# Layer 1 sliding-window attention: previous and current key blocks folded into one 128-wide score tile before the softmax, and split again after the transpose

A Trainium2 kernel in raw Bass, reviewed for correctness before it was run.

## The reference

~~~python
import math
import jax
import jax.numpy as jnp
from jax import lax
import numpy as np
D_MODEL = 2048
BATCH = 1
SEQ = 512
DEPTH = 2
N_EVEN = (DEPTH + 1) // 2
N_ODD = DEPTH // 2
RMS_EPS = 1e-6
DA_HEADS = 8
DA_QK_DIM = 64
DA_V_DIM = 2 * DA_QK_DIM
DA_WIDTH = DA_HEADS * DA_V_DIM
DA_QK_WIDTH = DA_HEADS * 2 * DA_QK_DIM
DA_QBLOCK = 128
GD_HEADS = 8
GD_DK = 128
GD_DV = 128
GD_WIDTH = GD_HEADS * GD_DV
GD_QKV = 2 * GD_HEADS * GD_DK + GD_WIDTH
GD_CONV = 4
GD_CHUNK = 64
EVEN_MIX = DA_WIDTH + GD_WIDTH
EV_A_END = 2 * DA_QK_WIDTH + 2 * DA_WIDTH
EV_SPLITS = (DA_QK_WIDTH, 2 * DA_QK_WIDTH, 2 * DA_QK_WIDTH + DA_WIDTH, EV_A_END, EV_A_END + GD_QKV, EV_A_END + GD_QKV + GD_WIDTH, EV_A_END + GD_QKV + GD_WIDTH + GD_HEADS)
EVEN_IN = EV_A_END + GD_QKV + GD_WIDTH + 2 * GD_HEADS
SW_HEADS = 32
SW_KV_HEADS = 4
SW_GROUP = SW_HEADS // SW_KV_HEADS
SW_HEAD_DIM = 64
SW_WIDTH = SW_HEADS * SW_HEAD_DIM
SW_KV_WIDTH = SW_KV_HEADS * SW_HEAD_DIM
SW_WINDOW = 128
ODD_SPLITS = (SW_WIDTH, SW_WIDTH + SW_KV_WIDTH, SW_WIDTH + 2 * SW_KV_WIDTH)
ODD_IN = 2 * SW_WIDTH + 2 * SW_KV_WIDTH
kernel_name = 'hybrid_diffattn_gdn_swa_adaln'
def rms_norm(x, w):
    xf = x.astype(jnp.float32)
    y = xf * lax.rsqrt(jnp.mean(xf * xf, axis=-1, keepdims=True) + RMS_EPS)
    return (y * w.astype(jnp.float32)).astype(x.dtype)
def l2_normalize(x):
    xf = x.astype(jnp.float32)
    return (xf * lax.rsqrt(jnp.sum(xf * xf, axis=-1, keepdims=True) + RMS_EPS)).astype(x.dtype)
def alibi_slopes(n):
    return 2.0 ** (-8.0 * jnp.arange(1, n + 1, dtype=jnp.float32) / n)
def causal_depthwise_conv(x, w):
    k_size, ch = w.shape
    return lax.conv_general_dilated(x, w[:, None, :].astype(x.dtype), window_strides=(1,), padding=[(k_size - 1, 0)], dimension_numbers=('NWC', 'WIO', 'NWC'), feature_group_count=ch)
def differential_attention(q, k, v, lam, lam_init, subln_w):
    b, t, h = q.shape[:3]
    scale = DA_QK_DIM ** -0.5
    slopes = alibi_slopes(h)[:, None, None, None]
    outs = []
    for blk in range(t // DA_QBLOCK):
        q0 = blk * DA_QBLOCK
        q1 = q0 + DA_QBLOCK
        dist = (jnp.arange(q0, q1)[:, None] - jnp.arange(q1)[None, :]).astype(jnp.float32)
        s = jnp.einsum('bqhmd,bkhmd->bhmqk', q[:, q0:q1], k[:, :q1]).astype(jnp.float32) * scale
        s = jnp.where(dist >= 0, s - slopes * dist, -jnp.inf)
        p = jax.nn.softmax(s, axis=-1)
        a = p[:, :, 0] - lam * p[:, :, 1]
        outs.append(jnp.einsum('bhqk,bkhd->bqhd', a.astype(v.dtype), v[:, :q1]))
    o = jnp.concatenate(outs, axis=1)
    o = rms_norm(o, subln_w) * (1.0 - lam_init)
    return o.reshape(b, t, h * DA_V_DIM)
def gated_delta_rule(q, k, v, g, beta):
    b, t, h, dk = q.shape
    dv = v.shape[-1]
    cs = GD_CHUNK
    n = t // cs
    f32 = jnp.float32
    def chunks(xs):
        xs = xs.astype(f32).reshape(b, n, cs, h, *xs.shape[3:])
        return jnp.moveaxis(xs, (1, 3), (0, 2))
    qc, kc, vc = chunks(q), chunks(k), chunks(v)
    gc = jnp.cumsum(chunks(g), axis=-1)
    bc = chunks(beta)
    idx = jnp.arange(cs)
    tril = idx[:, None] >= idx[None, :]
    strict = idx[:, None] > idx[None, :]
    decay = jnp.exp(jnp.where(tril, gc[..., :, None] - gc[..., None, :], -jnp.inf))
    kk = jnp.einsum('nbhid,nbhjd->nbhij', kc, kc)
    m_low = jnp.where(strict, bc[..., :, None] * kk * decay, 0.0)
    rhs = jnp.concatenate([bc[..., None] * vc, bc[..., None] * kc * jnp.exp(gc)[..., None]], axis=-1)
    sol = lax.linalg.triangular_solve(m_low + jnp.eye(cs, dtype=f32), rhs, left_side=True, lower=True, unit_diagonal=True)
    u, w = sol[..., :dv], sol[..., dv:]
    qk = jnp.where(tril, jnp.einsum('nbhid,nbhjd->nbhij', qc, kc) * decay, 0.0)
    def step(state, inp):
        q_i, k_i, u_i, w_i, g_i, qk_i = inp
        v_new = u_i - jnp.einsum('bhcd,bhde->bhce', w_i, state)
        o_i = jnp.einsum('bhcd,bhde->bhce', q_i * jnp.exp(g_i)[..., None], state) + jnp.einsum('bhij,bhje->bhie', qk_i, v_new)
        g_last = g_i[..., -1]
        state = state * jnp.exp(g_last)[..., None, None] + jnp.einsum('bhcd,bhce->bhde', k_i * jnp.exp(g_last[..., None] - g_i)[..., None], v_new)
        return state, o_i
    s0 = jnp.zeros((b, h, dk, dv), f32)
    _, o = lax.scan(step, s0, (qc, kc, u, w, gc, qk))
    return jnp.moveaxis(o, (0, 2), (1, 3)).reshape(b, t, h, dv)
def sliding_window_attention(q, k, v, sinks):
    b, t, hkv, grp, d = q.shape
    w = SW_WINDOW
    nb = t // w
    scale = d ** -0.5
    def band(xs):
        xb = xs.reshape(b, nb, w, hkv, d)
        prev = jnp.pad(xb, ((0, 0), (1, 0), (0, 0), (0, 0), (0, 0)))[:, :-1]
        return jnp.concatenate([prev, xb], axis=2)
    kb, vb = band(k), band(v)
    s = jnp.einsum('bnqhgd,bnkhd->bnhgqk', q.reshape(b, nb, w, hkv, grp, d), kb).astype(jnp.float32) * scale
    dist = jnp.arange(w)[:, None] + w - jnp.arange(2 * w)[None, :]
    key_abs = jnp.arange(nb)[:, None, None] * w + jnp.arange(2 * w)[None, None, :] - w
    valid = (dist >= 0) & (dist < w) & (key_abs >= 0)
    slopes = alibi_slopes(hkv * grp).reshape(hkv, grp)[:, :, None, None]
    s = jnp.where(valid[None, :, None, None], s - slopes * dist.astype(jnp.float32), -jnp.inf)
    sink = sinks.astype(jnp.float32).reshape(hkv, grp)[:, :, None, None]
    m = jnp.maximum(jnp.max(s, axis=-1, keepdims=True), sink)
    p = jnp.exp(s - m)
    p = p / (jnp.sum(p, axis=-1, keepdims=True) + jnp.exp(sink - m))
    o = jnp.einsum('bnhgqk,bnkhd->bnqhgd', p.astype(v.dtype), vb)
    return o.reshape(b, t, hkv * grp * d)
def even_mixer(h, w_in, w_out, lam_q1, lam_k1, lam_q2, lam_k2, diff_norm, conv_w, a_log, dt_bias, delta_norm, lam_init):
    b, t, _ = h.shape
    f32 = jnp.float32
    proj = h @ w_in
    a_q, a_k, a_v, a_z, b_qkv, b_z, b_beta, b_a = jnp.split(proj, EV_SPLITS, axis=-1)
    lam = jnp.exp(jnp.sum(lam_q1.astype(f32) * lam_k1.astype(f32))) - jnp.exp(jnp.sum(lam_q2.astype(f32) * lam_k2.astype(f32))) + lam_init
    o_a = differential_attention(a_q.reshape(b, t, DA_HEADS, 2, DA_QK_DIM), a_k.reshape(b, t, DA_HEADS, 2, DA_QK_DIM), a_v.reshape(b, t, DA_HEADS, DA_V_DIM), lam, lam_init, diff_norm)
    qkv = jax.nn.silu(causal_depthwise_conv(b_qkv, conv_w))
    g_q, g_k, g_v = jnp.split(qkv, (GD_HEADS * GD_DK, 2 * GD_HEADS * GD_DK), axis=-1)
    g_q = l2_normalize(g_q.reshape(b, t, GD_HEADS, GD_DK)) * (GD_DK ** -0.5)
    g_k = l2_normalize(g_k.reshape(b, t, GD_HEADS, GD_DK))
    g_v = g_v.reshape(b, t, GD_HEADS, GD_DV)
    beta = jax.nn.sigmoid(b_beta.astype(f32))
    g = -jnp.exp(a_log.astype(f32)) * jax.nn.softplus(b_a.astype(f32) + dt_bias.astype(f32))
    o_b = gated_delta_rule(g_q, g_k, g_v, g, beta).astype(h.dtype)
    o_b = rms_norm(o_b, delta_norm).reshape(b, t, GD_WIDTH)
    y = jnp.concatenate([o_a * jax.nn.silu(a_z), o_b * jax.nn.silu(b_z)], axis=-1)
    return y @ w_out
def odd_mixer(h, w_in, w_out, sinks):
    b, t, _ = h.shape
    proj = h @ w_in
    q, k, v, z = jnp.split(proj, ODD_SPLITS, axis=-1)
    o = sliding_window_attention(q.reshape(b, t, SW_KV_HEADS, SW_GROUP, SW_HEAD_DIM), k.reshape(b, t, SW_KV_HEADS, SW_HEAD_DIM), v.reshape(b, t, SW_KV_HEADS, SW_HEAD_DIM), sinks)
    return (o * jax.nn.silu(z)) @ w_out
def setup_inputs(seed: int = 0) -> dict:
    key = jax.random.key(seed)
    ks = jax.random.split(key, 21)
    f32 = jnp.float32
    d = D_MODEL
    def nrm(k, shape, s):
        return jax.random.normal(k, shape, f32) * s
    dt = jnp.exp(jax.random.uniform(ks[14], (N_EVEN, GD_HEADS), f32, math.log(1e-3), math.log(1e-1)))
    return {
        'x': nrm(ks[0], (BATCH, SEQ, d), 1.0),
        'c': nrm(ks[1], (BATCH, d), 1.0),
        'norm_w': 1.0 + nrm(ks[2], (DEPTH, d), 0.02),
        'ada_w': nrm(ks[3], (DEPTH, d, 3 * d), 0.5 * d ** -0.5),
        'ada_b': nrm(ks[4], (DEPTH, 3 * d), 0.02),
        'ev_w_in': nrm(ks[5], (N_EVEN, d, EVEN_IN), d ** -0.5),
        'ev_w_out': nrm(ks[6], (N_EVEN, EVEN_MIX, d), EVEN_MIX ** -0.5),
        'ev_lam_q1': nrm(ks[7], (N_EVEN, DA_QK_DIM), 0.1),
        'ev_lam_k1': nrm(ks[8], (N_EVEN, DA_QK_DIM), 0.1),
        'ev_lam_q2': nrm(ks[9], (N_EVEN, DA_QK_DIM), 0.1),
        'ev_lam_k2': nrm(ks[10], (N_EVEN, DA_QK_DIM), 0.1),
        'ev_diff_norm': 1.0 + nrm(ks[11], (N_EVEN, DA_V_DIM), 0.02),
        'ev_conv_w': nrm(ks[12], (N_EVEN, GD_CONV, GD_QKV), GD_CONV ** -0.5),
        'ev_A_log': jnp.log(jax.random.uniform(ks[13], (N_EVEN, GD_HEADS), f32, 1.0, 16.0)),
        'ev_dt_bias': dt + jnp.log(-jnp.expm1(-dt)),
        'ev_delta_norm': 1.0 + nrm(ks[15], (N_EVEN, GD_DV), 0.02),
        'od_w_in': nrm(ks[16], (N_ODD, d, ODD_IN), d ** -0.5),
        'od_w_out': nrm(ks[17], (N_ODD, SW_WIDTH, d), SW_WIDTH ** -0.5),
        'od_sinks': nrm(ks[18], (N_ODD, SW_HEADS), 0.5),
        'final_norm_w': 1.0 + nrm(ks[19], (d,), 0.02),
    }
def reference(x, c, norm_w, ada_w, ada_b, ev_w_in, ev_w_out, ev_lam_q1, ev_lam_k1, ev_lam_q2, ev_lam_k2, ev_diff_norm, ev_conv_w, ev_A_log, ev_dt_bias, ev_delta_norm, od_w_in, od_w_out, od_sinks, final_norm_w):
    cond = jax.nn.silu(c)
    for layer in range(DEPTH):
        mod = cond @ ada_w[layer] + ada_b[layer]
        shift, scale, gate = jnp.split(mod[:, None, :], 3, axis=-1)
        h = rms_norm(x, norm_w[layer]) * (1.0 + scale) + shift
        i = layer // 2
        if layer % 2 == 0:
            lam_init = 0.8 - 0.6 * math.exp(-0.3 * layer)
            y = even_mixer(h, ev_w_in[i], ev_w_out[i], ev_lam_q1[i], ev_lam_k1[i], ev_lam_q2[i], ev_lam_k2[i], ev_diff_norm[i], ev_conv_w[i], ev_A_log[i], ev_dt_bias[i], ev_delta_norm[i], lam_init)
        else:
            y = odd_mixer(h, od_w_in[i], od_w_out[i], od_sinks[i])
        x = x + gate * y
    return rms_norm(x, final_norm_w)
_drawn_inputs = setup_inputs
def setup_inputs(seed=0):
    import zlib
    import numpy as np
    out = dict(_drawn_inputs(seed))
    spreads = {}
    factors = {'norm_w': 8.0,
     'ada_b': 3.316,
     'ev_lam_q1': 64.0,
     'ev_lam_k1': 64.0,
     'ev_lam_q2': 8.0,
     'ev_lam_k2': 8.0,
     'ev_diff_norm': 8.0,
     'ev_A_log': 3.03,
     'ev_delta_norm': 8.0,
     'od_sinks': 64.0,
     'final_norm_w': 8.382}
    for name, (base, spread) in spreads.items():
        noise = np.random.default_rng([zlib.crc32(name.encode()), seed]).standard_normal(out[name].shape)
        drawn = base * np.exp(spread * noise) if base else spread * noise
        out[name] = jnp.asarray(drawn.astype(out[name].dtype))
    for name, factor in factors.items():
        out[name] = (out[name] * factor).astype(out[name].dtype)
    return out
~~~

## The kernel before

This version passed the check below.

Parts that the change does not touch are left out, as marked.

~~~python
from contextlib import ExitStack
import numpy as np
import concourse.bass as bass
from concourse import mybir
F32 = mybir.dt.float32
F32R = mybir.dt.float32r
ALU = mybir.AluOpType
ACT = mybir.ActivationFunctionType
AX = mybir.AxisListType.X
P = 128
D = 2048
T = 512
KC = D // P
TT = T // P
CS = 64
EPS = 1e-6
LAM_INIT = 0.2
BIG = 1e30
NH0 = 8
NC0 = 8
SEC0 = [5, 4, 6, 7, 0, 1, 2, 3]
NG1 = 4
GH = 8
SLOTS = 8
CONST_PARTS = [("ident", 128), ("ones", 128), ("tri", 128), ("lev", 5 * 32), ("neg", 128),
# ... lines 26 to 30 left out
CONST_W = _n
PARAM_PARTS = [("cols", 66), ("conv_w", 96), ("ada_b", 96), ("dtb", 8), ("alog", 8), ("sink", 32)]
# ... lines 33 to 36 left out
PARAM_W = _n
def constants():
# ... lines 39 to 50 left out
    c["id32"] = (i == j)
    c["quad"] = (p[:, None] // 32 % 2) == np.arange(2)[None, :]
    dist = p[:, None] + (T - P) - np.arange(T)[None, :]
    c["dist0"] = np.where(dist >= 0, dist, BIG)
    c["slope0"] = np.broadcast_to(2.0 ** (-8.0 * np.arange(1, 9) / 8), (P, 8))
    c["slope1"] = np.broadcast_to(2.0 ** (-8.0 * np.arange(1, 33) / 32), (P, 32))
    c["part"] = np.broadcast_to(np.repeat([1.0, 1.0 / P], 32), (P, 64))
    c["spread"] = np.broadcast_to(p[:, None] % 32 == 0, (P, P))
    c["nbias"] = np.stack([np.repeat([4 * EPS, 4 * EPS, EPS, 0.0], 32), np.repeat([0.0, -0.5 * np.log(P), 0.0, 0.0], 32)], axis=1)
    c["sel"] = (p[:, None] % 64) == 32 * np.arange(2)[None, :]
    first = np.concatenate([np.asarray(c[name], np.float32) for name, _ in CONST_PARTS], axis=1)
    w = np.arange(256)[None, :]
    d1 = p[:, None] + P - w
    band = np.where((d1 >= 0) & (d1 < P), d1, BIG)
    block0 = np.where((d1 >= 0) & (d1 < P) & (w >= P), d1, BIG)
    second = np.concatenate([block0, band, band, band], axis=1).astype(np.float32)
    sums = np.concatenate([np.asarray(c[name], np.float32) for name in ("upto", "after", "even")], axis=1)
    return np.ascontiguousarray(first), np.ascontiguousarray(second), np.ascontiguousarray(sums)
def build(nc, t, debug=None):
    ctx = ExitStack()
    with ctx:
        def sb(name, shape, dt=F32, where=ctx):
            return where.enter_context(nc.sbuf_tensor(name, shape, dt))
        def sem(name):
            return ctx.enter_context(nc.semaphore(name))
        mov_hi = sb("mov_hi", [P, KC * T], F32R)
        mov_lo = sb("mov_lo", [P, KC * T], F32R)
        res = sb("res", [P, KC * T])
        w_raw = [sb(f"w_raw{i}", [P, KC * P]) for i in range(2)]
        w_hi = [sb(f"w_hi{i}", [P, KC * P], F32R) for i in range(2)]
        w_lo = [sb(f"w_lo{i}", [P, KC * P], F32R) for i in range(2)]
        const = sb("const", [P, CONST_W])
        ADA_W = 512
# ... lines 84 to 100 left out
        egl = sb("egl", [P, 4, 8])
        def con(name, rows=slice(0, P)):
            a, w = CONST_AT[name]
            return const[rows, a:a + w]
# ... lines 105 to 133 left out
        XX = sb("XX", [P, 2, P], where=l0)
        X64 = sb("X64", [CS, 4 * CS], where=l0)
        bU = sb("bU", [P, T], where=l0)
        WT = sb("WT", [P, 4, P], where=l0)
        qg = sb("qg", [P, T], where=l0)
        S = sb("S", [P, P], where=l0)
        vnew = sb("vnew", [P, P], where=l0)
        aq = sb("aq", [P, T], where=l0)
        ak = sb("ak", [P, T], where=l0)
        vtok = sb("vtok", [P, TT, P], where=l0)
        pa = [sb(f"pa{i}", [P, T], where=l0) for i in range(2)]
        AT = sb("AT", [P, 10 * P], where=l0)
        stat = sb("stat", [P, 16], where=l0)
        tA = qg
        MT = AT[:, 0:4 * CS].rearrange("p (t c) -> p t c", t=4)
        CT, MD = [AT[:, a:a + P].rearrange("p (t c) -> p t c", t=4) for a in (4 * CS, 4 * CS + P)]
        Y = AT[:, 8 * CS:8 * CS + P]
        YA = AT[:, 12 * CS:16 * CS]
        dec = pa[0][:].rearrange("p (t c) -> p t c", t=4)
        XT2 = dec
        MO = tmpQ[:, 0:4 * CS].rearrange("p (t c) -> p t c", t=4)
        l0.close()
        l1 = ExitStack()
        dist1 = sb("dist1", [P, 4 * 256], where=l1)
        kcur = sb("kcur", [P, P + T], where=l1)
        vall = sb("vall", [P, TT, 256], where=l1)
        kv_f = sb("kv_f", [P, T], where=l1)
        vcur = sb("vcur", [P, TT, 64], where=l1)
        st1 = [sb(f"st1{i}", [P, 17], where=l1) for i in range(2)]
        u1 = sb("u1", [P, T], where=l1)
        between = ExitStack()
        xr = [sb(f"xr{i}", [P, T], where=between) for i in range(2)]
        osq = [sb(f"osq{i}", [P, T], where=between) for i in range(2)]
        sqa0 = sb("sqa0", [P, T], where=between)
        rstd1 = sb("rstd1", [P, T], where=between)
        h1 = [sb(f"h1{i}", [P, T], where=between) for i in range(2)]
        between.close()
        q1 = sb("q1", [P, 4 * T], where=l1)
        pr = [sb(f"pr{i}", [P, 1024], where=l1) for i in range(2)]
        prT = [sb(f"prT{i}", [P, 1024], where=l1) for i in range(2)]
        l1.close()
        fin = ExitStack()
        xr2 = [sb(f"xr2{i}", [P, T], where=fin) for i in range(2)]
        osq2 = [sb(f"osq2{i}", [P, T], where=fin) for i in range(2)]
        sqa1 = sb("sqa1", [P, T], where=fin)
        rs2 = [sb(f"rs2{i}", [P, T], where=fin) for i in range(2)]
        fin.close()
        psum = ctx.enter_context(nc.psum_tensor("psum", [P, 8, 512], F32))
        bank = [psum[:, i, :] for i in range(8)]
        PJ = bank[0:2]
        SA0, SA1, TR, OA, GO, GW = bank[2:8]
        x_spill = nc.dram_tensor("x_spill", [KC, P, T], F32).ap()
        k_spill = nc.dram_tensor("k_spill", [256, T], F32).ap()
        g_spill = nc.dram_tensor("g_spill", [NH0, T], F32).ap()
# ... lines 188 to 287 left out
        oss_ok = sem("oss_ok")
        acc_ok = sem("acc_ok")
        in_kv = sem("in_kv")
        k_out = sem("k_out")
        kvf_ok = sem("kvf_ok")
        half_ok = sem("half_ok")
        vup_ok = sem("vup_ok")
        vall_ok = sem("vall_ok")
        vcur_ok = sem("vcur_ok")
        q1_ok = sem("q1_ok")
        th1_ok = sem("th1_ok")
        z1_ok = sem("z1_ok")
        s1_ok = sem("s1_ok")
        t1_ok = sem("t1_ok")
        m1_ok = sem("m1_ok")
        p1_ok = sem("p1_ok")
        r1_ok = sem("r1_ok")
        tr1_ok = sem("tr1_ok")
        ev1_ok = sem("ev1_ok")
        pv1_ok = sem("pv1_ok")
        y1_ok = sem("y1_ok")
        fsc_ok = sem("fsc_ok")
        frs_ok = [sem(f"frs_ok{i}") for i in range(2)]
        fo_ok = sem("fo_ok")
        po_ok = sem("po_ok")
        stored = sem("stored")
        def wait(eng, s, v):
            if v > 0:
                eng.wait_ge(s, v)
        class Chain:
            def __init__(self, eng, s):
# ... lines 319 to 323 left out
        N_POOL = 5
        ADA_AT = [32 + 4 * b for b in (0, 1, 2, 3, 8, 9, 10, 11, 4, 5, 6, 7, 12, 13, 14, 15)]
        B_OUT0, B_L1 = NH0, NH0 + 4
        OUT_D, OUT_P = [(5, 7), (7, 9), (9, 11), (11, 13), (13, 14), (14, 15), (15, 16)], [(0, 1), (1, 2), (2, 3), (3, 4), (4, 5)]
        N_BA, N_L0, N_OUT0, N_KV, N_L1, N_OUT1 = 0, 1, 65, 81, 85, 117
        N_END = 133
# ... lines 330 to 335 left out
        R = [slice(0, 64), slice(64, 128)]
        Q = [slice(32 * q, 32 * q + 32) for q in range(4)]
        WSUB, WDN, LAMA, LAMB, LEPS, LAM, NBIAS = 0, 1, 2, 3, 4, 5, 24
        C_NORM, C_FIN, C_DIFF, C_DELTA = 16, 48, 64, 65
        LATE = [k for k in range(KC) if k % NH0 < NH0 - 1] + [KC - 1, NH0 - 1]
        DA_S, DA_C, DA_T = (0, 5, 8, 13), (4, 7, 12, 15), (5, 8, 13, 18)
        SCAN = ((60, 62), (64, 66), (67, 69), (70, 72))
# ... lines 343 to 357 left out
        def _(sp):
# ... lines 359 to 361 left out
            def load_w(it, m, n0):
                wait(sp, w_lo_ok, it * (4 * m) + 4 * (n0 - 1))
                sp.dma_start(w_raw[w_ring(n0)][:], w_pack[bass.ds(it * m + n0, 1), :, :].rearrange("a p c -> (a p) c"))\
                    .then_inc(in_w[w_ring(n0)], 16)
            def first_ada(r, kk):
                wait(sp, ada_p_used, r * KC + (kk - 7))
                sp.dma_start(ada_p[kk % 8], ada_first[bass.ds(r * KC + kk, 1), :, :].rearrange("a p c -> (a p) c"))\
                    .then_inc(in_ada_p[kk % 8], 16)
# ... lines 370 to 388 left out
            def ada_pair(n):
                wait(sp, ada_used, 2 * n - 2)
                sp.dma_start(ada_t[:, n % 2 * 2 * ADA_W:(n % 2 + 1) * 2 * ADA_W], ada_late[n]).then_inc(in_ada[n % 2], 16)
            def head_loads(h):
                for c in range(NC0):
# ... lines 394 to 400 left out
                    if c == 5 and h < NH0 - 1:
                        sp.wait_ge(qg_ok, h + 1)
                        sp.dma_start(gB[:], g_spill[h + 1:h + 2, :].to_broadcast([P, T])).then_inc(in_g, 16)
            for h in range(NH0):
                head_loads(h)
            def out_loads(i, n0, nxt, xr_, base, last, ahead=0):
                for c in range(2):
                    wait(sp, res_ok, i * 2 + (base + c - 1))
                    n = 2 * i + c
                    sp.dma_start(xr_[c][:], x_spill[n] if base else t["x_t"][n // 4, :, n % 4 * T:n % 4 * T + T])\
# ... lines 411 to 433 left out
            for c in range(1, 3):
                load_w(0, 0, N_KV + c + 1)
            sp.dma_start(dist1[:], t["consts1"]).then_inc(in_kv, 16)
            load_w(0, 0, N_L1)
            for c in range(2):
# ... lines 439 to 442 left out
            def group_loads(g):
                for c in range(1, 9):
                    if c == 2:
                        wait(sp, s1_ok, g * GH)
                        for r in range(2):
                            sp.dma_start(kcur[R[r], P:P + T],
# ... lines 449 to 472 left out
        def _(pe):
# ... lines 474 to 494 left out
            AR = [GO, GW]
# ... lines 496 to 502 left out
            def ada_columns(r):
                pe.wait_ge(ada_row_ok, r + 1)
                wait(pe, ada_col_out, r)
                for j in range(4):
                    o = 2 * (4 * r + j)
# ... lines 508 to 661 left out
            def scan_b(h, c):
                cc = slice(c * P, c * P + P)
                if c == 0:
                    wait(pe, gy_ok, h)
                pe.wait_ge(vn_ok, h * 4 + c + 1)
                mm(GO[:, cc], S[:], qg[:, cc], start=True, stop=False)
# ... lines 668 to 677 left out
            def scores(h, b):
# ... lines 679 to 684 left out
                E = P * (b + 1)
# ... lines 686 to 704 left out
            def ada_stage(b, out):
                pe.wait_ge(ada_used, 16 * (b + 1))
                wait(pe, ada_out, b)
                for j in range(4):
                    ins = mm(out[:, j:j + 1], ada_acc[:, j * P:j * P + P], ones[:, 0:1], start=True, stop=True)
# ... lines 710 to 770 left out
            def row_sums(stage, osq_):
# ... lines 772 to 775 left out
                pe.wait_ge(osq_ok, KC * (stage + 1))
                mm(TR, ones, osq_[1][:], start=False, stop=True).then_inc(oss_ok, 1)
            def out_chunks(i, n0, base, first, last, osq_):
                for c in range(2):
# ... lines 780 to 798 left out
                for s in (SLOTS - 2, SLOTS - 1):
                    proj_slot(N_KV + c, 0, 0, s, first=2 * KC)
            for c in (2, 3):
                for s in range(SLOTS):
                    proj_slot(N_KV + c, 0, 0, s, (kvf_ok, c - 1))
            pe.wait_ge(kvf_ok, 3)
            for i in range(TT):
                ins = nc.tensor.transpose(GO[:, i * P:i * P + P], kv_f[:, i * P:i * P + P], ident)
            ins.then_inc(vup_ok, 1)
            def v_second():
                pe.wait_ge(kvf_ok, 4)
                pe.wait_ge(vall_ok, 1)
                for i in range(TT):
                    ins = nc.tensor.transpose(GO[:, i * P:i * P + P], kv_f[:, i * P:i * P + P], ident)
                ins.then_inc(vup_ok, 1)
            tr1 = lambda n: psum[:, 4 + n // 2, (n % 2) * 256:(n % 2) * 256 + 256]
            def scores1(g, w, hf):
                if w == 0 and hf == 0:
                    pe.wait_ge(in_kv, g * 32 + 48)
                if hf == 0:
                    pe.wait_ge(q1_ok, g * 4 + w + 1)
                wait(pe, t1_ok, 16 * g + 4 * w + 2 * hf)
                for n in (2 * hf, 2 * hf + 1):
                    for r in range(2):
                        ins = mm((SA0, SA1)[r][:, n % 2 * 256:n % 2 * 256 + 256], q1[R[r], w * T + n * P:w * T + n * P + P],
                                 kcur[R[r], n * P:n * P + 256], start=True, stop=True)
                ins.then_inc(s1_ok, 1)
            def turn1(g, u):
                pe.wait_ge(r1_ok, g * GH + u + 1)
                if u > 0 or g > 0:
                    pe.wait_ge(ev1_ok, g * GH + u)
                for n in range(4):
                    for j in range(2):
                        if n == 0 and j == 0:
                            continue
                        ins = nc.tensor.transpose(tr1(n)[:, j * P:j * P + P],
                                                  pr[u % 2][:, n * 256 + j * P:n * 256 + j * P + P], ident)
                ins.then_inc(tr1_ok, 1)
            def values1(g, w):
                if w == 0:
                    pe.wait_ge(vcur_ok, g + 1)
                pe.wait_ge(ev1_ok, g * GH + 2 * w + 2)
                if w > 0 or g > 0:
                    pe.wait_ge(y1_ok, g * 4 + w)
                for n in range(4):
                    for j in range(2):
                        if n == 0 and j == 0:
                            continue
                        for r in range(2):
                            ins = mm(GO[R[r], n * P:n * P + P], vcur[:, n - 1 + j, :],
                                     prT[r][:, n * 256 + j * P:n * 256 + j * P + P],
                                     start=(j == 0 or n == 0), stop=(j == 1))
                ins.then_inc(pv1_ok, 1)
            def group_stages(g):
                st = {}
                for w in range(4):
                    st.setdefault(L1_T[g][w][0], []).append(lambda w=w: turn1(g, 2 * w))
                    st.setdefault(L1_T[g][w][1], []).append(lambda w=w: turn1(g, 2 * w + 1))
                    st.setdefault(L1_V[g][w], []).append(lambda w=w: values1(g, w))
                    st.setdefault(16 * w + 9, []).append(lambda w=w: scores1(g, w, 0))
                    st.setdefault(16 * w + 11, []).append(lambda w=w: scores1(g, w, 1))
                st[59].append(lambda: ada_stage(B_L1 + g, GW))
                return st
            def group(g, before=None):
                st = merged(group_stages(g), group_stages(before) if before is not None else {66: [v_second]})
                for s in range(8 * SLOTS):
# ... lines 865 to 896 left out
        def _(act):
            f = nc.scalar.activation
            step = Chain(act, a_step)
            def split_hi(n0, m, it, q):
                r = w_ring(n0)
                if q == 0:
                    act.wait_ge(in_w[r], half(it, m, n0) * 16 + 16)
                    wait(act, proj, it * m + (n0 - 1))
                c = slice(q * 4 * P, q * 4 * P + 4 * P)
                f(w_hi[r][:, c], w_raw[r][:, c], ACT.Copy).then_inc(w_hi_ok, 1)
            act.wait_ge(in_par, 32)
            f(silu_c[:], cols[:, 0:KC], ACT.Tanh, scale=0.5).then_inc(tanh_c, 1)
# ... lines 909 to 918 left out
            def affine(k, A, B, buf, base):
                act.wait_ge(hn_ok, base + k + 1)
                step(f(buf, buf, ACT.Identity, scale=A, bias=B))
                f(mov_hi[:, k * T:k * T + T], buf, ACT.Copy).then_inc(hi_ok, 1)
            act.wait_ge(ss_k, 1)
            rstd(rstd0[:], TR, 1.0 / D).then_inc(rstd_ok, 1)
            act.wait_ge(gsteps, 1)
            f(small[:, 8:10], small[:, 8:10], ACT.Exp)
            f(small[:, 16:24], alog, ACT.Exp).then_inc(gsteps_a, 1)
            for r in range(4):
                act.wait_ge(ada_p_used, KC * (r + 1))
                wait(act, ada_col, r)
                f(ada_row[:], (GO, GW)[r % 2], ACT.Copy).then_inc(ada_row_ok, 1)
                if r == 0:
                    for n in (N_BA, N_L0):
# ... lines 934 to 938 left out
            act.wait_ge(proj, 1)
            f(ba_f[:], PJ[0], ACT.Copy).then_inc(ba_sb, 1)
            def gates_a():
                act.wait_ge(gsteps, 2)
# ... lines 943 to 945 left out
            def gates_b():
                act.wait_ge(gsteps, 3)
                for j, dst in ((1, c_kg), (2, c_kd)):
                    f(dst[:].rearrange("p t h -> p (t h)"), OA[:, 32 * j:32 * j + 32], ACT.Exp)
                f(egl[:].rearrange("p t h -> p (t h)"), OA[:, 96:128], ACT.Exp).then_inc(gsteps_a, 1)
            def to_raw(h, i):
                c = (0, 1, 2, 6)[i]
                n0 = N_L0 + c
                act.wait_ge(proj, h * 8 + (n0 + 1))
                if i > 0:
                    act.wait_ge(conv_ok, h * 3 + i)
                f(raw[:, 3:3 + T], PJ[w_ring(n0)], ACT.Copy).then_inc(raw_in, 1)
            def conv_tanh(h, i):
                act.wait_ge(conv_ok, h * 3 + i + 1)
# ... lines 960 to 970 left out
            def aqk_out(h, i):
                n0 = N_L0 + 4 + i
                act.wait_ge(proj, h * 8 + (n0 + 1))
                f((aq, ak)[i][:], PJ[w_ring(n0)], ACT.Copy, scale=(0.125, 1.0)[i]).then_inc(aqk_ok, 1)
            def decays(h):
                act.wait_ge(dT_ok, h + 1)
                f(pa[0][:], pa[0][:], ACT.Exp).then_inc(dec_ok, 1)
                for i in range(TT):
                    rows = (GW if h == 0 else gB)[:, i * P:i * P + P]
                    ins = f(gB[:, i * P:i * P + P], rows, ACT.Exp, bias=first_sum[:, i, h:h + 1])
                ins.then_inc(egc_ok, 1)
            def v_copy(h):
                act.wait_ge(vtr_ok, h + 1)
                f(cv[:], TR, ACT.Copy).then_inc(vt_ok, 1)
            def y_copy(h, l):
                act.wait_ge(y_ok, h * 5 + l)
                if l < 5:
                    f(Y, SA0[:, 0:P], ACT.Copy).then_inc(yev_ok[l], 1)
                else:
                    f(Y[Q[1], :], SA0[Q[1], 0:P], ACT.Copy)
                    f(Y[Q[3], :], SA0[Q[3], 0:P], ACT.Copy).then_inc(yev_ok[l], 1)
            def across_copy(h):
                act.wait_ge(off_ok[0], h + 1)
                f(YA[R[1], :], SA0[R[1], 0:256], ACT.Copy).then_inc(off_ok[1], 1)
            def w_copy(h):
                act.wait_ge(W_ok, h + 1)
                f(WT[:], tile4(SA1), ACT.Copy).then_inc(wt_ok, 1)
            def vtok_copy(h):
                act.wait_ge(avt_ok, h + 1)
                f(vtok[:], tile4(TR), ACT.Copy).then_inc(vtok_ok, 1)
            def exps(h, b):
                E = P * (b + 1)
# ... lines 1003 to 1006 left out
            def turn_copy(h, b):
                act.wait_ge(at_ok, h * 4 + b + 1)
                a = b * (b + 1) // 2 * P
                f(AT[:, a:a + (b + 1) * P], TR[:, 0:(b + 1) * P], ACT.Copy).then_inc(ATev_ok, 1)
            def rule_square(h):
                act.wait_ge(so_ok, h * 4 + 4)
                f(tA[:], GO, ACT.Square).then_inc(gsq_ok, 1)
            def att_square(h):
                act.wait_ge(pv_ok, h + 1)
                f(pa[1][:], OA, ACT.Square).then_inc(dsq_ok, 1)
            def all_rstd(before, h):
                rows = slice(0 if h is not None else 64, P if before is not None else 64)
                nc.scalar.preload_act_table_set("natural_log_exp_and_others")
                act.wait_ge(sums_ok, (before + 1 if h is None else h) + 1)
                step(f(tmpK[rows, :], SA0[rows, :], ACT.Ln, bias=small[rows, NBIAS:NBIAS + 1]))
                f(tmpK[rows, :], tmpK[rows, :], ACT.Exp, scale=-0.5, bias=con("nbias", rows)[:, 1:2]).then_inc(rn_ok, 1)
            def spread_copies(before, idx):
                act.wait_ge(spread_ok, idx + 1)
                f(pa[1][:], GW, ACT.Copy).then_inc(drn_ok, 1)
                f(tA[:], TR, ACT.Copy).then_inc(grn_ok, 1)
            def tail_stages(h):
                st = {}
# ... lines 1029 to 1067 left out
            def split_y(j):
                k = LATE[j]
                act.wait_ge(gy_ok if k >= NH0 else dy_ok, k % NH0 + 1)
                f(mov_hi[:, k * T:k * T + T], res[:, k * T:k * T + T], ACT.Copy).then_inc(hi_ok, 1)
            for s in range(max(tail) + 1):
                for g in tail.get(s, []):
# ... lines 1074 to 1100 left out
            act.wait_ge(oss_ok, 1)
            rstd(rstd1[:], TR, 1.0 / D).then_inc(rstd_ok, 1)
            for k in range(KC):
                affine(k, modA[:, KC + k:KC + k + 1], mod[:, 48 + k:48 + k + 1], (h1 + osq)[k % 4][:], KC)
            for c in range(4):
# ... lines 1106 to 1110 left out
                if c == 3:
                    act.wait_ge(vup_ok, 1)
                f(kv_f[:], PJ[w_ring(N_KV + c)], ACT.Copy).then_inc(kvf_ok, 1)
            def z1_tanh(g, w):
                n0 = N_L1 + 2 * w + 1
                act.wait_ge(proj, g * 8 + (n0 + 1))
                if w > 0 or g > 0:
                    act.wait_ge(z1_ok, g * 4 + w)
                f(u1[:], PJ[w_ring(n0)], ACT.Tanh, scale=0.5).then_inc(th1_ok, 1)
            def q1_copy(g, w):
                n0 = N_L1 + 2 * w
                act.wait_ge(proj, g * 8 + (n0 + 1))
                f(q1[:, w * T:w * T + T], PJ[w_ring(n0)], ACT.Copy, scale=0.125).then_inc(q1_ok, 1)
            def exps1(g, u):
                act.wait_ge(m1_ok, g * GH + u + 1)
                for n in range(4):
                    f(pr[u % 2][:, n * 256:n * 256 + 256], pr[u % 2][:, n * 256:n * 256 + 256], ACT.Exp,
                      scale=-1.0, bias=st1[u % 2][:, n:n + 1], accum_out=st1[u % 2][:, 4 + n:5 + n])
                f(st1[u % 2][:, 8:12], st1[u % 2][:, 0:4], ACT.Exp, bias=st1[u % 2][:, 16:17]).then_inc(p1_ok, 1)
            def turn1_copy(g, u):
                act.wait_ge(tr1_ok, g * GH + u + 1)
                if u >= 2 or g > 0:
                    act.wait_ge(pv1_ok, g * 4 + u // 2)
                f(prT[u % 2][:, P:1024], psum[:, 4:6, :].rearrange("p a c -> p (a c)")[:, P:1024], ACT.Copy)\
                    .then_inc(ev1_ok, 1)
            def group_stages(g):
                st = {}
                for w in range(4):
                    st.setdefault(16 * w + 12, []).append(lambda w=w: exps1(g, 2 * w))
                    st.setdefault(16 * w + 14, []).append(lambda w=w: exps1(g, 2 * w + 1))
                    st.setdefault(L1_T[g][w][0], []).append(lambda w=w: turn1_copy(g, 2 * w))
                    st.setdefault(L1_T[g][w][1], []).append(lambda w=w: turn1_copy(g, 2 * w + 1))
                return st
            def group(g, before=None):
                st = merged(group_stages(g), group_stages(before) if before is not None else {})
                for s in range(8 * SLOTS):
                    if s % SLOTS == 0 and s > 0:
                        (z1_tanh if s // SLOTS % 2 == 0 else q1_copy)(g, (s // SLOTS - 1) // 2)
                    if g == NG1 - 1 and s == 8 * SLOTS - 2:
                        act.wait_ge(half_ok, 1)
                        split_y1(range(0, 2))
                    for h in st.get(s, []):
                        h()
                    if s % 2 == 0:
                        split_hi(N_L1 + s // SLOTS + 1, 8, g, s % SLOTS // 2)
                if g == NG1 - 1:
                    split_y1(range(2, 4))
                z1_tanh(g, 3)
            def split_y1(ks):
                for k in ks:
                    act.wait_ge(y1_ok, k + 1)
                    f(mov_hi[:, k * T:k * T + T], res[:, k * T:k * T + T], ACT.Copy).then_inc(hi_ok, 1)
            group(0)
            for g in range(1, NG1):
# ... lines 1165 to 1185 left out
            step(f(rs2[0][:], TR, ACT.Ln, scale=1.0 / D, bias=EPS))
            f(GO, rs2[0][:], ACT.Exp, scale=-0.5).then_inc(frs_ok[0], 1)
            f(rs2[1][:], rs2[0][:], ACT.Exp, scale=-0.5).then_inc(frs_ok[1], 1)
        @block.vector
        def _(dve):
            V = nc.vector
# ... lines 1192 to 1211 left out
            def ada_next(b, kk):
# ... lines 1213 to 1215 left out
                else:
                    wait(dve, ada_sum, b)
                ada_tile(kk)
            def ada_finish(b, out):
# ... lines 1220 to 1222 left out
            def norm_split(buf, rs, base, chunks):
                for k in range(chunks.start, chunks.stop + 2):
# ... lines 1225 to 1228 left out
                    if k >= chunks.start + 2:
                        j = k - 2
                        dve.wait_ge(hi_ok, base + j + 1)
                        V.tensor_tensor(mov_lo[:, j * T:j * T + T], buf[j % 4][:], mov_hi[:, j * T:j * T + T].bitcast(F32),
                                        ALU.subtract).then_inc(lo_ok, 1)
            for k in range(1, KC):
                dve.wait_ge(sq_ok, k + 1)
# ... lines 1236 to 1291 left out
            def gates_c():
                dve.wait_ge(gsum, 1)
                flat = lambda ap: ap[:].rearrange("p t h -> p (t h)")
                V.tensor_copy(flat(gc), OA[:, 0:32])
                V.tensor_copy(kd[0:NH0, :], TR[0:NH0, :]).then_inc(grow_ok, 1)
                V.tensor_copy(flat(first_sum), OA[:, 128:160]).then_inc(gsteps, 1)
            def gates_d():
                V.tensor_scalar(hbeta[:], beta[:], 0.5, None, ALU.mult)
# ... lines 1300 to 1329 left out
            def spread_g(h):
                V.tensor_copy(tile4(gB[:]), head_col(gate_g, h).to_broadcast([P, 4, P])).then_inc(gB_ok, 1)
            def norm_mul(h):
                dve.wait_ge(spread_ok, h + 1)
                for dst, n in ((ck, SA0), (cq, SA1)):
                    V.tensor_tensor(dst[:], dst[:], n, ALU.mult).then_inc(qkn_ok, 1)
            def decay_exponents(h):
# ... lines 1337 to 1341 left out
                step(V.tensor_tensor(dec, tile4(GW if h == 0 else gB[:]), head_col(gc, h).to_broadcast([P, 4, P]), ALU.subtract))
                V.tensor_tensor(dec, dec, con("neg").unsqueeze(1).to_broadcast([P, 4, P]), ALU.add).then_inc(dT_ok, 1)
            def q_decay(h):
                dve.wait_ge(egc_ok, h + 1)
# ... lines 1346 to 1363 left out
            def corner_beta(h):
                dve.wait_ge(kk_out, 2 * h + 2)
                V.tensor_tensor(MO[R[0]], MO[R[0]], head_col(beta, h)[R[0]].to_broadcast([64, 4, 64]), ALU.mult).then_inc(mo_ok, 1)
            def k_scaled(h, i):
                dve.wait_ge(ktr_ok, h + 1)
# ... lines 1369 to 1372 left out
            X_, XT_ = XX[:, 0, :], XX[:, 1, :]
# ... lines 1374 to 1381 left out
            def inverse_level(h, l):
# ... lines 1383 to 1400 left out
                else:
                    for r in range(2):
                        V.tensor_scalar(XT2[Q[2 * r], :, 64 * r + 32:64 * r + 64], tile4(SA1[Q[2 * r], P:2 * P]), -1.0, None, ALU.mult)
                    V.tensor_scalar(tile4(X64[:])[Q[1], :, 0:32], tile4(SA1[Q[1], 0:P]), -1.0, None, ALU.mult).then_inc(xfin_ok, 1)
            def across(h):
                dve.wait_ge(off_ok[2], h + 1)
                V.tensor_scalar(XT2[R[0], :, 64:128], tile4(SA1[R[0], 0:256]), -1.0, None, ALU.mult).then_inc(off_ok[3], 1)
            def u_scaled(h):
                dve.wait_ge(U_ok, h + 1)
                V.tensor_tensor(tile4(bU[:]), tile4(SA0), head_col(hbeta, h).to_broadcast([P, 4, P]), ALU.mult).then_inc(bU_ok, 1)
                V.memset(S[:], 0.0).then_inc(S_ok, 1)
            def new_values(h, c):
# ... lines 1413 to 1426 left out
            def biased(h, b):
                E = P * (b + 1)
                for m, src in ((0, SA0), (1, SA1)):
# ... lines 1430 to 1432 left out
                    V.scalar_tensor_tensor(out=pa[m][:, 0:E], in0=con("dist0")[:, T - E:T],
                                           scalar=con("slope0")[:, bass.ds(h, 1)], in1=src[:, 0:E],
                                           op0=ALU.mult, op1=ALU.subtract).then_inc(da_t, 1)
                for m in range(2):
                    dve.wait_ge(da_t, h * 8 + (2 * b + m + 1))
                    V.tensor_reduce(stat[:, m:m + 1], pa[m][:, 0:E], AX, ALU.min).then_inc(da_m, 1)
            def combine(h, b):
                E = P * (b + 1)
# ... lines 1441 to 1496 left out
            def split_y(j):
                k = LATE[j]
                dve.wait_ge(hi_ok, KC + j + 1)
                V.tensor_tensor(mov_lo[:, k * T:k * T + T], res[:, k * T:k * T + T],
                                mov_hi[:, k * T:k * T + T].bitcast(F32), ALU.subtract).then_inc(lo_ok, 1)
            for s in range(max(tail) + 1):
                for g in tail.get(s, []):
# ... lines 1504 to 1552 left out
                for q in range(4):
                    split_lo(N_KV + c + 1, 0, 0, q)
            dve.wait_ge(vup_ok, 1)
            V.tensor_copy(vall[:, :, 0:P], tile4(GO)).then_inc(vall_ok, 1)
            dve.wait_ge(spilled, 16 * 16)
            def v_second():
                dve.wait_ge(vup_ok, 2)
                step(V.tensor_copy(vall[:, :, P:2 * P], tile4(GO)))
            def z1_silu(g, c):
                dve.wait_ge(th1_ok, g * 4 + c + 1)
                V.scalar_tensor_tensor(out=res[:, bass.ds(g * (4 * T) + c * T, T)], in0=u1[:], scalar=1.0,
                                       in1=PJ[w_ring(N_L1 + 2 * c + 1)], op0=ALU.add, op1=ALU.mult).then_inc(z1_ok, 1)
            blk = lambda ap: ap.rearrange("p (n c) -> p n c", n=4)
            def biased1(g, w, hf):
                dve.wait_ge(s1_ok, 8 * g + 2 * w + hf + 1)
                if hf == 0:
                    wait(dve, tr1_ok, GH * g + 2 * w)
                for r in range(2):
                    V.scalar_tensor_tensor(out=pr[r][:, hf * 512:hf * 512 + 512], in0=dist1[:, hf * 512:hf * 512 + 512],
                                           scalar=con("slope1")[:, g * GH + 2 * w + r:g * GH + 2 * w + r + 1],
                                           in1=(SA0, SA1)[r], op0=ALU.mult, op1=ALU.subtract).then_inc(t1_ok, 1)
            def maxima1(g, w, r):
                u, s_ = g * GH + 2 * w + r, st1[r]
                dve.wait_ge(t1_ok, 16 * g + 4 * w + 3 + r)
                step(V.tensor_reduce(s_[:, 0:4], blk(pr[r][:]), AX, ALU.min))
                V.tensor_copy(s_[:, 16:17], sink[:, u:u + 1])
                V.tensor_scalar(s_[:, 0:4], s_[:, 0:4], nsink[:, u:u + 1], None, ALU.min).then_inc(m1_ok, 1)
            def normalize1(g, u):
                s_ = st1[u % 2]
                dve.wait_ge(p1_ok, g * GH + u + 1)
                step(V.tensor_tensor(s_[:, 4:8], s_[:, 4:8], s_[:, 8:12], ALU.add))
                step(V.reciprocal(s_[:, 12:16], s_[:, 4:8]))
                V.tensor_tensor(blk(pr[u % 2][:]), blk(pr[u % 2][:]),
                                s_[:, 12:16].unsqueeze(2).to_broadcast([P, 4, 256]), ALU.mult).then_inc(r1_ok, 1)
            def gated1(g, w):
                dve.wait_ge(pv1_ok, g * 4 + w + 1)
                dve.wait_ge(z1_ok, g * 4 + w + 1)
                y = res[:, bass.ds(g * (4 * T) + w * T, T)]
                V.scalar_tensor_tensor(out=y, in0=GO, scalar=0.5, in1=y, op0=ALU.mult, op1=ALU.mult).then_inc(y1_ok, 1)
            def v_group(g):
                V.tensor_copy(vcur[:], vall[:, :, bass.ds(g * 64, 64)]).then_inc(vcur_ok, 1)
            def group_stages(g):
                st = {14: [lambda: v_group(g)]}
                for w in range(4):
                    st.setdefault(L1_V[g][w], []).append(lambda w=w: gated1(g, w))
                    st.setdefault(16 * w + 9, []).append(lambda w=w: biased1(g, w, 0))
                    st.setdefault(16 * w + 11, []).append(lambda w=w: biased1(g, w, 1))
                    st.setdefault(16 * w + 12, []).append(lambda w=w: maxima1(g, w, 0))
                    st.setdefault(16 * w + 13, []).append(lambda w=w: maxima1(g, w, 1))
                    st.setdefault(16 * w + 15, []).append(lambda w=w: normalize1(g, 2 * w))
                    st.setdefault(16 * w + 16, []).append(lambda w=w: normalize1(g, 2 * w + 1))
                st[61] = st.get(61, []) + [lambda: ada_finish(B_L1 + g, GW)]
                return st
            def group(g, before=None):
                st = merged(group_stages(g), group_stages(before) if before is not None else {66: [v_second]})
                for s in range(8 * SLOTS):
                    if s % (2 * SLOTS) == 0 and s > 0:
                        z1_silu(g, s // (2 * SLOTS) - 1)
                    for h in st.get(s, []):
                        h()
# ... lines 1613 to 1619 left out
            def split_y1(ks):
                for k in ks:
                    dve.wait_ge(hi_ok, 3 * KC + k + 1)
                    V.tensor_tensor(mov_lo[:, k * T:k * T + T], res[:, k * T:k * T + T],
                                    mov_hi[:, k * T:k * T + T].bitcast(F32), ALU.subtract).then_inc(lo_ok, 1)
            group(0)
            for g in range(1, NG1):
# ... lines 1627 to 1676 left out
def kernel(**inputs):
# ... lines 1678 to 1685 left out
    t = {name: nc.dram_tensor(f"in_{name}", list(a.shape), F32, kind="ExternalInput").ap() for name, a in arrays.items()}
    t["out"] = nc.dram_tensor("out_0", [D, T], F32, kind="ExternalOutput").ap()
# ... lines 1688 to 1691 left out
~~~

## The change

With a window of 128 and blocks of 128, each (query, key column) pair is valid in exactly one of the previous and the current key block. The change takes the elementwise minimum of the two biased negative scores, so maxima, exponentials and normalisation handle 4×128 columns per head instead of 4×256, and transposes 4×128 instead of 7×128. After the transpose, two 0/1 triangular masks appended to `consts1` separate the probabilities into a previous-block part and a current-block part for the value matmuls. The PSUM evacuation moves from the scalar to the vector engine, and transposes alternate between banks `TR` and `OA` for double buffering.

~~~diff
--- before.py
+++ after.py
@@ -62,9 +62,9 @@
     w = np.arange(256)[None, :]
     d1 = p[:, None] + P - w
     band = np.where((d1 >= 0) & (d1 < P), d1, BIG)
     block0 = np.where((d1 >= 0) & (d1 < P) & (w >= P), d1, BIG)
-    second = np.concatenate([block0, band, band, band], axis=1).astype(np.float32)
+    second = np.concatenate([block0, band, band, band, p[:, None] > p[None, :], p[:, None] <= p[None, :]], axis=1).astype(np.float32)
     sums = np.concatenate([np.asarray(c[name], np.float32) for name in ("upto", "after", "even")], axis=1)
     return np.ascontiguousarray(first), np.ascontiguousarray(second), np.ascontiguousarray(sums)
 def build(nc, t, debug=None):
     ctx = ExitStack()
@@ -153,9 +153,9 @@
         XT2 = dec
         MO = tmpQ[:, 0:4 * CS].rearrange("p (t c) -> p t c", t=4)
         l0.close()
         l1 = ExitStack()
-        dist1 = sb("dist1", [P, 4 * 256], where=l1)
+        dist1 = sb("dist1", [P, 4 * 256 + 2 * P], where=l1)
         kcur = sb("kcur", [P, P + T], where=l1)
         vall = sb("vall", [P, TT, 256], where=l1)
         kv_f = sb("kv_f", [P, T], where=l1)
         vcur = sb("vcur", [P, TT, 64], where=l1)
@@ -168,9 +168,10 @@
         rstd1 = sb("rstd1", [P, T], where=between)
         h1 = [sb(f"h1{i}", [P, T], where=between) for i in range(2)]
         between.close()
         q1 = sb("q1", [P, 4 * T], where=l1)
-        pr = [sb(f"pr{i}", [P, 1024], where=l1) for i in range(2)]
+        both = [sb(f"both{i}", [P, T], where=l1) for i in range(2)]
+        pr = [sb(f"pr{i}", [P, T], where=l1) for i in range(2)]
         prT = [sb(f"prT{i}", [P, 1024], where=l1) for i in range(2)]
         l1.close()
         fin = ExitStack()
         xr2 = [sb(f"xr2{i}", [P, T], where=fin) for i in range(2)]
@@ -299,8 +300,9 @@
         z1_ok = sem("z1_ok")
         s1_ok = sem("s1_ok")
         t1_ok = sem("t1_ok")
         m1_ok = sem("m1_ok")
+        mn1_ok = sem("mn1_ok")
         p1_ok = sem("p1_ok")
         r1_ok = sem("r1_ok")
         tr1_ok = sem("tr1_ok")
         ev1_ok = sem("ev1_ok")
@@ -810,9 +812,8 @@
                 pe.wait_ge(vall_ok, 1)
                 for i in range(TT):
                     ins = nc.tensor.transpose(GO[:, i * P:i * P + P], kv_f[:, i * P:i * P + P], ident)
                 ins.then_inc(vup_ok, 1)
-            tr1 = lambda n: psum[:, 4 + n // 2, (n % 2) * 256:(n % 2) * 256 + 256]
             def scores1(g, w, hf):
                 if w == 0 and hf == 0:
                     pe.wait_ge(in_kv, g * 32 + 48)
                 if hf == 0:
@@ -824,16 +825,11 @@
                                  kcur[R[r], n * P:n * P + 256], start=True, stop=True)
                 ins.then_inc(s1_ok, 1)
             def turn1(g, u):
                 pe.wait_ge(r1_ok, g * GH + u + 1)
-                if u > 0 or g > 0:
-                    pe.wait_ge(ev1_ok, g * GH + u)
+                wait(pe, ev1_ok, g * GH + u - 1)
                 for n in range(4):
-                    for j in range(2):
-                        if n == 0 and j == 0:
-                            continue
-                        ins = nc.tensor.transpose(tr1(n)[:, j * P:j * P + P],
-                                                  pr[u % 2][:, n * 256 + j * P:n * 256 + j * P + P], ident)
+                    ins = nc.tensor.transpose((TR, OA)[u % 2][:, n * P:n * P + P], pr[u % 2][:, n * P:n * P + P], ident)
                 ins.then_inc(tr1_ok, 1)
             def values1(g, w):
                 if w == 0:
                     pe.wait_ge(vcur_ok, g + 1)
@@ -845,9 +841,9 @@
                         if n == 0 and j == 0:
                             continue
                         for r in range(2):
                             ins = mm(GO[R[r], n * P:n * P + P], vcur[:, n - 1 + j, :],
-                                     prT[r][:, n * 256 + j * P:n * 256 + j * P + P],
+                                     prT[r][:, j * T + n * P:j * T + n * P + P],
                                      start=(j == 0 or n == 0), stop=(j == 1))
                 ins.then_inc(pv1_ok, 1)
             def group_stages(g):
                 st = {}
@@ -1123,24 +1119,16 @@
                 f(q1[:, w * T:w * T + T], PJ[w_ring(n0)], ACT.Copy, scale=0.125).then_inc(q1_ok, 1)
             def exps1(g, u):
                 act.wait_ge(m1_ok, g * GH + u + 1)
                 for n in range(4):
-                    f(pr[u % 2][:, n * 256:n * 256 + 256], pr[u % 2][:, n * 256:n * 256 + 256], ACT.Exp,
+                    f(pr[u % 2][:, n * P:n * P + P], pr[u % 2][:, n * P:n * P + P], ACT.Exp,
                       scale=-1.0, bias=st1[u % 2][:, n:n + 1], accum_out=st1[u % 2][:, 4 + n:5 + n])
                 f(st1[u % 2][:, 8:12], st1[u % 2][:, 0:4], ACT.Exp, bias=st1[u % 2][:, 16:17]).then_inc(p1_ok, 1)
-            def turn1_copy(g, u):
-                act.wait_ge(tr1_ok, g * GH + u + 1)
-                if u >= 2 or g > 0:
-                    act.wait_ge(pv1_ok, g * 4 + u // 2)
-                f(prT[u % 2][:, P:1024], psum[:, 4:6, :].rearrange("p a c -> p (a c)")[:, P:1024], ACT.Copy)\
-                    .then_inc(ev1_ok, 1)
             def group_stages(g):
                 st = {}
                 for w in range(4):
                     st.setdefault(16 * w + 12, []).append(lambda w=w: exps1(g, 2 * w))
                     st.setdefault(16 * w + 14, []).append(lambda w=w: exps1(g, 2 * w + 1))
-                    st.setdefault(L1_T[g][w][0], []).append(lambda w=w: turn1_copy(g, 2 * w))
-                    st.setdefault(L1_T[g][w][1], []).append(lambda w=w: turn1_copy(g, 2 * w + 1))
                 return st
             def group(g, before=None):
                 st = merged(group_stages(g), group_stages(before) if before is not None else {})
                 for s in range(8 * SLOTS):
@@ -1564,17 +1552,30 @@
                                        in1=PJ[w_ring(N_L1 + 2 * c + 1)], op0=ALU.add, op1=ALU.mult).then_inc(z1_ok, 1)
             blk = lambda ap: ap.rearrange("p (n c) -> p n c", n=4)
             def biased1(g, w, hf):
                 dve.wait_ge(s1_ok, 8 * g + 2 * w + hf + 1)
+                for r in range(2):
+                    V.scalar_tensor_tensor(out=both[r][:], in0=dist1[:, hf * 512:hf * 512 + 512],
+                                           scalar=con("slope1")[:, g * GH + 2 * w + r:g * GH + 2 * w + r + 1],
+                                           in1=(SA0, SA1)[r], op0=ALU.mult, op1=ALU.subtract).then_inc(t1_ok, 1)
                 if hf == 0:
                     wait(dve, tr1_ok, GH * g + 2 * w)
                 for r in range(2):
-                    V.scalar_tensor_tensor(out=pr[r][:, hf * 512:hf * 512 + 512], in0=dist1[:, hf * 512:hf * 512 + 512],
-                                           scalar=con("slope1")[:, g * GH + 2 * w + r:g * GH + 2 * w + r + 1],
-                                           in1=(SA0, SA1)[r], op0=ALU.mult, op1=ALU.subtract).then_inc(t1_ok, 1)
+                    dve.wait_ge(t1_ok, 16 * g + 4 * w + 2 * hf + r + 1)
+                    two = both[r][:].rearrange("p (n j c) -> p n j c", n=2, j=2)
+                    V.tensor_tensor(pr[r][:, hf * 256:hf * 256 + 256].rearrange("p (n c) -> p n c", n=2),
+                                    two[:, :, 0, :], two[:, :, 1, :], ALU.min).then_inc(mn1_ok, 1)
+            def turn1_parts(g, u):
+                dve.wait_ge(tr1_ok, g * GH + u + 1)
+                if u >= 2 or g > 0:
+                    dve.wait_ge(pv1_ok, g * 4 + u // 2)
+                for j in range(2):
+                    part = dist1[:, 1024 + j * P:1024 + j * P + P].unsqueeze(1).to_broadcast([P, 4, P])
+                    ins = V.tensor_tensor(tile4(prT[u % 2][:, j * T:j * T + T]), tile4((TR, OA)[u % 2]), part, ALU.mult)
+                ins.then_inc(ev1_ok, 1)
             def maxima1(g, w, r):
                 u, s_ = g * GH + 2 * w + r, st1[r]
-                dve.wait_ge(t1_ok, 16 * g + 4 * w + 3 + r)
+                dve.wait_ge(mn1_ok, 16 * g + 4 * w + 3 + r)
                 step(V.tensor_reduce(s_[:, 0:4], blk(pr[r][:]), AX, ALU.min))
                 V.tensor_copy(s_[:, 16:17], sink[:, u:u + 1])
                 V.tensor_scalar(s_[:, 0:4], s_[:, 0:4], nsink[:, u:u + 1], None, ALU.min).then_inc(m1_ok, 1)
             def normalize1(g, u):
@@ -1582,9 +1583,9 @@
                 dve.wait_ge(p1_ok, g * GH + u + 1)
                 step(V.tensor_tensor(s_[:, 4:8], s_[:, 4:8], s_[:, 8:12], ALU.add))
                 step(V.reciprocal(s_[:, 12:16], s_[:, 4:8]))
                 V.tensor_tensor(blk(pr[u % 2][:]), blk(pr[u % 2][:]),
-                                s_[:, 12:16].unsqueeze(2).to_broadcast([P, 4, 256]), ALU.mult).then_inc(r1_ok, 1)
+                                s_[:, 12:16].unsqueeze(2).to_broadcast([P, 4, P]), ALU.mult).then_inc(r1_ok, 1)
             def gated1(g, w):
                 dve.wait_ge(pv1_ok, g * 4 + w + 1)
                 dve.wait_ge(z1_ok, g * 4 + w + 1)
                 y = res[:, bass.ds(g * (4 * T) + w * T, T)]
@@ -1593,8 +1594,10 @@
                 V.tensor_copy(vcur[:], vall[:, :, bass.ds(g * 64, 64)]).then_inc(vcur_ok, 1)
             def group_stages(g):
                 st = {14: [lambda: v_group(g)]}
                 for w in range(4):
+                    st.setdefault(L1_T[g][w][0], []).append(lambda w=w: turn1_parts(g, 2 * w))
+                    st.setdefault(L1_T[g][w][1], []).append(lambda w=w: turn1_parts(g, 2 * w + 1))
                     st.setdefault(L1_V[g][w], []).append(lambda w=w: gated1(g, w))
                     st.setdefault(16 * w + 9, []).append(lambda w=w: biased1(g, w, 0))
                     st.setdefault(16 * w + 11, []).append(lambda w=w: biased1(g, w, 1))
                     st.setdefault(16 * w + 12, []).append(lambda w=w: maxima1(g, w, 0))
~~~

## The check

The check is the build for the chip, then a run in the instruction-level simulator with its race detector on. The run must end, and the outputs must be finite and agree with the reference within bounds. The ways it can end:

A. it passes
B. a data race: two accesses to the same memory (SBUF, PSUM or DRAM) that nothing orders, a PSUM bank conflict among them
C. a semaphore race: a wait that different increments can meet, or an increment or clear that is not ordered with a wait and can change what the wait sees
D. deadlock or hang: instructions wait on each other for ever, whether the build finds the cycle, the simulator stops, or the run times out
E. NaN or inf turns up in an output or on the way
F. wrong values: finite, but they differ from the reference by more than the check allows
G. a read of memory that was never written or still holds another tile's data, or an access out of bounds
H. the build refuses the kernel: no space, an operand or instruction that the hardware rules do not allow, or a check of the builder such as low-precision accumulation
I. the chip stops the program with an error

## The review, before the run

**Algebra and layout.** The previous block is valid for c > p and the current block for c <= p, so exactly one side escapes `BIG`. The smallest slope, 2^-8, still gives about 3.9e27, so `ALU.min` picks the valid score.
- In block 0 the entries with c > p stay near 1e30·slope, and their exponential is 0.
- After the transpose the partition is c and the column is p. `p[:, None] > p[None, :]` therefore selects the previous part (j=0) and `<=` the current part (j=1).
- `values1` reads `prT[r][:, j * T + n * P:...]` against `vcur[:, n - 1 + j, :]`, which agrees. It still skips n=0, j=0.
- `both` is viewed as (n j c), matching the score columns `n % 2 * 256`. The min writes `pr` at `hf * 256`, matching the four 128-wide slices in `exps1`.

**Counts.** `biased1` raises `t1_ok` twice and `mn1_ok` twice per half, so four of each per w and 16 per group.
- The wait `16 * g + 4 * w + 2 * hf + r + 1` meets its own STT.
- `maxima1` waits for `mn1_ok` at 4w+3+r, which is the second-half min for that r. The first half precedes it on the same engine.
- `scores1` needs only the STT reads of `SA0`/`SA1`, and `t1_ok` still counts those.

**TR / OA.** For U = 8g+u, `turn1` waits `ev1_ok` >= U-1, so `turn1_parts` of U-2, the last reader of that bank, is done. PE writes one bank while the vector engine reads the other. Each parts instruction has one PSUM input and one SBUF mask. All four transposes are written before `tr1_ok` rises.

**prT.** `turn1_parts` waits `pv1_ok` for the previous w. `values1` waits `ev1_ok` at 2w+2, and that increment sits on the second of two in-order writes.

**pr.** The min waits `tr1_ok` >= 8g+2w before writing. That follows the previous normalisation, the exponentials and the transposes.

**both.** RAW is covered by the `t1_ok` wait. The second half overwrites `both[r]` after the first half's min read it, with no semaphore between. These are in-order reads and writes on one engine, and earlier code appears to depend on the same order: `norm_split` reuses `buf[k % 4]`.

**Memory.** `both` plus `pr` takes 2048 columns, the same as the old `pr`, so l1 grows only by 256 columns in `dist1`.
- `both` lands on `sqa0` and `rstd1`, and `pr` on `h1`. All are finished before group 0.
- In the final phase `osq2` covers the new masks. It is written after an output chunk, which needs every `y1_ok` and so every `ev1_ok`.
- `xr2` still covers only the band columns.
- The l1 and `between` buffers move by 1 KiB relative to the l0 buffers beneath them. `xr` is loaded early, and the waits around that load are not shown.
- l1 is now about 10400 columns. The visible l0 list plus its omitted part looks at least as large, so space should suffice.

**Deadlock, least trusted place.** The vector engine now blocks on `tr1_ok` in the stage where PE issues `turn1`.
- `turn1_parts` is appended ahead of `gated1`, `biased1` and `normalize1` of the same w. That mirrors PE's order of turn, turn, values, scores.
- A cycle would come from `L1_T[g][w][1]` at or before 16w+16 (or `[0]` at or before 16w+15), which would put the parts before their own `normalize1`. These tables are not shown, but transposes would normally be set later than that.
- Weight splits run a chunk ahead, so PE does not need the vector engine's later work in that stage.
- `turn1` no longer needs the immediately preceding evacuation. The STTs now come before the `tr1_ok` wait, which only loosens the order.
- The drain after the last group must run the stages generically for `turn1_parts(3, 6)` and `(3, 7)` to be issued. That code is not shown.

**Numerics.** Multiplying by 0 or 1 is exact, and all values are finite.

Chances: A 75%, B 8%, C 1%, D 8%, E 1%, F 2%, G 1%, H 4%, I 0%.
Forecast: A.

## The result

The version failed with a data race.

~~~text
RaceCondition: Single-core race (core 0)
WRITE(both0) without proper synchronization with prior op READ(both0) which is DVE instruction #1549, but this WRITE is only synchronized with DVE instructions through #1548.
Prior Instruction I-17550 : DVE TensorTensor wait:S[t1_ok]>=1 out=[dt.float32@pr0_set:[[512, 128], [1, 256]]] in=[dt.float32@both0_set:[[512, 128], [256, 2], [1, 128]], dt.float32@both0_set+128:[[512, 128], [256, 2], [1, 128]]] op=AluOpType.min  update:S[mn1_ok]++1
Current Instruction I-17556 : DVE TensorScalarPtr wait:S[s1_ok]>=2 out=[dt.float32@both0_set:[[512, 128], [1, 512]]] in=[dt.float32@dist1_set+512:[[1280, 128], [1, 512]], dt.float32@const_set+1226:[[1454, 128], [1, 1]], dt.float32@psum_set+1024:[[4096, 128], [1, 512]]] op0=AluOpType.mult reverse0=False op1=AluOpType.subtract reverse1=False apply_transpose=False is_tensor_scalar_addr=False is_scalar_tensor_tensor=True is_tensor_tensor_scan=False negate_second_output=False  update:S[t1_ok]++1
~~~

## The repair

A later version passed the same check. Against the failing version:

~~~diff
--- before.py
+++ after.py
@@ -1548,18 +1548,20 @@
                 step(V.tensor_copy(vall[:, :, P:2 * P], tile4(GO)))
             def z1_silu(g, c):
                 dve.wait_ge(th1_ok, g * 4 + c + 1)
                 V.scalar_tensor_tensor(out=res[:, bass.ds(g * (4 * T) + c * T, T)], in0=u1[:], scalar=1.0,
                                        in1=PJ[w_ring(N_L1 + 2 * c + 1)], op0=ALU.add, op1=ALU.mult).then_inc(z1_ok, 1)
             blk = lambda ap: ap.rearrange("p (n c) -> p n c", n=4)
             def biased1(g, w, hf):
                 dve.wait_ge(s1_ok, 8 * g + 2 * w + hf + 1)
                 for r in range(2):
+                    if g + w + hf > 0:
+                        dve.wait_ge(mn1_ok, 16 * g + 4 * w + 2 * hf - 1 + r)
                     V.scalar_tensor_tensor(out=both[r][:], in0=dist1[:, hf * 512:hf * 512 + 512],
                                            scalar=con("slope1")[:, g * GH + 2 * w + r:g * GH + 2 * w + r + 1],
                                            in1=(SA0, SA1)[r], op0=ALU.mult, op1=ALU.subtract).then_inc(t1_ok, 1)
                 if hf == 0:
                     wait(dve, tr1_ok, GH * g + 2 * w)
                 for r in range(2):
                     dve.wait_ge(t1_ok, 16 * g + 4 * w + 2 * hf + r + 1)
                     two = both[r][:].rearrange("p (n j c) -> p n j c", n=2, j=2)
                     V.tensor_tensor(pr[r][:, hf * 256:hf * 256 + 256].rearrange("p (n c) -> p n c", n=2),
~~~

## Why

**The fault.** The change puts a staging buffer, `both[r]`, between the biased scores and `pr[r]`. There is one buffer per head of the pair, and both halves of a trip use it. `biased1` fills it with a `scalar_tensor_tensor` (STT). It then reads it with `V.tensor_tensor(..., two[:, :, 0, :], two[:, :, 1, :], ALU.min).then_inc(mn1_ok, 1)`. The call for the second half overwrites `both[r][:]` after waiting on `s1_ok`. In the reported trip no wait ties that write to the min that read the buffer before it.

**The trip in the message.** Both instructions can be counted out from their waits.
- The prior one waits for `t1_ok` >= 1. The line `16 * g + 4 * w + 2 * hf + r + 1` gives 1 only at g=0, w=0, hf=0, r=0. It is the first min, reading `both0` and writing `pr0`.
- The current one waits for `s1_ok` >= 2. The line `8 * g + 2 * w + hf + 1` gives 2 at g=0, w=0, hf=1. It reads `dist1` from column 512 and writes `both0`, so it is the r=0 STT of the second half.

**What was ordered.**
1. The first half's two STTs raise `t1_ok` to 2.
2. The tensor engine's second `scores1` waits for `16 * g + 4 * w + 2 * hf` = 2 on `t1_ok`, then raises `s1_ok` to 2.
3. So `s1_ok` >= 2 proves that the two STTs are done. The second min's own wait for `t1_ok` >= 2 proves no more than that.

The mins increment `mn1_ok`, and before the second half nothing waits on it. This fits "only synchronized with DVE instructions through #1548": #1548 would be the second STT and #1549 the first min. That numbering is inferred from program order.

**Why the old code was clean here.** The old STT wrote `pr[r][:, hf * 512:hf * 512 + 512]`, so the two halves wrote different columns. The wait on `tr1_ok` at hf=0 covered reuse in the next trip. Folding the halves through one 512-wide buffer created a write after read that did not exist before.

**Which reuses were open.** At hf=0 of a later w in a group, the ordering was already there. `maxima1(g, w, 1)`, at stage 16w+13, waits for `mn1_ok` at 16g+4w+4. That count includes the second-half mins, and it comes before `biased1` of w+1 at stage 16w+25. The open place is hf=1. The r=1 write has the same gap as r=0, but the message reports a single pair. On later trips other waits between stages 16w+9 and 16w+11 might cover it; the evidence does not settle that.

**The repair.** The line `dve.wait_ge(mn1_ok, 16 * g + 4 * w + 2 * hf - 1 + r)` removes the race. Before a given half, `mn1_ok` can reach 16g+4w+2hf. The previous half's r=0 min is increment number 16g+4w+2hf-1, and its r=1 min is the next. Each STT therefore waits for exactly the min that last read its buffer: 1 and 2 for the reported half.

The guard `if g + w + hf > 0:` skips the first half, where no earlier reader exists and the values would be -1 and 0. The awaited mins come earlier in the same engine's queue, so the wait cannot form a cycle.

This cures the missing order and does not hide it from the checker. At hf=0 within a group the wait is redundant but harmless. The repair has no other lines. Since that version passed, no other part of the change needed mending for this check.

## On a chip

The evidence does not show that a chip would go wrong. The Trainium skill's Vector engine page measures, between two Vector instructions with no semaphore, stale data for a same-engine read after a write, and says that one intervening Vector instruction removes it; it gives no measurement for a write after a read between two instructions. In the code at least one Vector instruction stands between each min and the write that follows it, so harm looks unlikely, but that is not run.

## The review in hindsight

The review found the exact place and then excused it. It wrote that the second half "overwrites `both[r]` after the first half's min read it, with no semaphore between" and closed the point with "in-order reads and writes on one engine". It gave B 8% and chose A.

The unchecked assumption was that program order on the vector engine counts as ordering. The changed code argues against it: the new line `dve.wait_ge(t1_ok, 16 * g + 4 * w + 2 * hf + r + 1)` makes the vector engine wait for its own STT, and `maxima1` waits on `mn1_ok`, which the same engine raises. Code that puts semaphores on its own engine's results gives no licence to leave out the reverse direction.

The support it named, `norm_split` with `buf[k % 4]`, could not carry the conclusion. The vector engine's write to that buffer is not printed. Asking which wait between hf=0 and hf=1 counts `mn1_ok` would have returned none.

The deadlock place that it trusted least did not block: the repaired version passed with the stage tables unchanged.

## What to carry to other kernels

When a change adds a staging buffer that one engine both fills and drains, find the last reader of each buffer and look for a wait on that reader's semaphore before the next fill. A semaphore count that the fill itself raises, as with `t1_ok` here, does not show that the later read of that fill is done. Here the race detector did not accept program order on the vector engine as protection for a write after a read. When writes that used to go to separate column ranges are folded into one buffer, recheck every reuse within the trip as well as from trip to trip.
